# A change to a kernel

A Trainium2 kernel in raw Bass. Each change is traced through the code before it is run; then its result is given, and at the end why.

## The inputs

From the reference program:

~~~python
D_MODEL = 1024
BATCH = 1
SEQ = 1024
DEPTH = 1
GRID_W = 64
CTX_LEN = 256
RET_HEADS = 4
RET_DV = D_MODEL // (2 * RET_HEADS)
RET_DK = RET_DV // 2
HG_HEADS = 4
HG_DV = D_MODEL // (2 * HG_HEADS)
HG_DK = HG_DV
RET_QK_W = RET_HEADS * RET_DK
RET_V_W = RET_HEADS * RET_DV
HG_K_W = HG_HEADS * HG_DK
HG_V_W = HG_HEADS * HG_DV
PROJ_WIDTHS = (RET_QK_W, RET_QK_W, RET_V_W, RET_V_W, HG_K_W, HG_K_W, HG_K_W, HG_V_W, HG_V_W)
PROJ_W = sum(PROJ_WIDTHS)
CHUNK = 64
ROPE_BASE = 10000.0
EPS = 1e-6
N_EXPERTS = 32
TOP_K = 4
D_FF = D_MODEL
SWIGLU_LIMIT = 7.0
SWIGLU_ALPHA = 1.702
MOE_BLOCK = 128
kernel_name = "hybrid_retention_hgrn2_moe_dit"
_drawn_inputs = setup_inputs
def setup_inputs(seed: int = 0) -> dict:
    key = jax.random.key(seed)
    ks = jax.random.split(key, 20)
    f32 = jnp.float32
    sd = D_MODEL ** -0.5
    nrm = lambda k, s: jax.random.normal(k, s, f32)
    return {
        "x": nrm(ks[0], (BATCH, SEQ, D_MODEL)),
        "c": nrm(ks[1], (BATCH, D_MODEL)),
        "ctx": nrm(ks[2], (BATCH, CTX_LEN, D_MODEL)),
        "c_ctx": nrm(ks[3], (D_MODEL,)),
        "w_ada": nrm(ks[4], (DEPTH, D_MODEL, 6 * D_MODEL)) * sd,
        "b_ada": nrm(ks[5], (DEPTH, 6 * D_MODEL)) * 0.02,
        "norm_mix_w": 1.0 + 0.02 * nrm(ks[6], (DEPTH, D_MODEL)),
        "norm_ffn_w": 1.0 + 0.02 * nrm(ks[7], (DEPTH, D_MODEL)),
        "w_in": nrm(ks[8], (DEPTH, D_MODEL, PROJ_W)) * sd,
        "w_out": nrm(ks[9], (DEPTH, D_MODEL, D_MODEL)) * sd,
        "hg_lb": nrm(ks[10], (DEPTH + 1, 2, HG_K_W)) * 0.5,
        "hg_norm_w": 1.0 + 0.02 * nrm(ks[11], (DEPTH, HG_DV)),
        "router_w": nrm(ks[12], (DEPTH, D_MODEL, N_EXPERTS)) * sd,
        "router_b": nrm(ks[13], (DEPTH, N_EXPERTS)) * 0.01,
        "w1": nrm(ks[14], (DEPTH, N_EXPERTS, D_MODEL, 2 * D_FF)) * sd,
        "b1": nrm(ks[15], (DEPTH, N_EXPERTS, 2 * D_FF)) * 0.02,
        "w2": nrm(ks[16], (DEPTH, N_EXPERTS, D_FF, D_MODEL)) * (D_FF ** -0.5),
        "b2": nrm(ks[17], (DEPTH, N_EXPERTS, D_MODEL)) * 0.02,
        "norm_final_w": 1.0 + 0.02 * nrm(ks[18], (D_MODEL,)),
    }
def setup_inputs(seed=0):
    import zlib
    import numpy as np
    out = dict(_drawn_inputs(seed))
    spreads = {}
    factors = {'hg_lb': 2.714,
     'hg_norm_w': 2.982,
     'router_b': 2.855,
     'b1': 6.587,
     'b2': 8.0,
     'norm_final_w': 2.874}
    for name, (base, spread) in spreads.items():
        noise = np.random.default_rng([zlib.crc32(name.encode()), seed]).standard_normal(out[name].shape)
        drawn = base * np.exp(spread * noise) if base else spread * noise
        out[name] = jnp.asarray(drawn.astype(out[name].dtype))
    for name, factor in factors.items():
        out[name] = (out[name] * factor).astype(out[name].dtype)
    return out
~~~

## The kernel

This version passes the check below. Parts that the changes do not touch are left out, as marked.

~~~python
from contextlib import ExitStack
from itertools import accumulate
import numpy as np
import concourse.bass as bass
from concourse import mybir
F32 = mybir.dt.float32
F32R = mybir.dt.float32r
U32 = mybir.dt.uint32
I32 = mybir.dt.int32
ALU = mybir.AluOpType
ACT = mybir.ActivationFunctionType
AX = mybir.AxisListType
P = 128
D = 1024
KT = D // P
CTX, SEQ = 256, 1024
CT, LT = CTX // P, SEQ // P
NT = CT + LT
N = CTX + SEQ
HEADS = 4
# ... lines 21 to 23 left out
NE = 32
TOPK = 4
EPS = 1e-6
CAP = 256
LIMIT = 7.0
PARTS = SEQ // CAP
UNITS = NE + TOPK * SEQ // CAP
SLOTS = 4
WSLOT = 2048
PIECES, RING = 12, 4
SBUF_TOP = 229344
LEVELS = [64, 32, 16, 8, 4, 2, 1]
# ... lines 36 to 38 left out
def constants():
# ... lines 40 to 66 left out
    e, part = np.arange(NE)[:, None], CAP * np.arange(PARTS)[None]
# ... lines 68 to 78 left out
    def wait(self, n=None):
# ... lines 80 to 106 left out
def modulate(nc, m, dram, keep):
    with ExitStack() as ctx:
        t = Machine(nc, ctx).stage(keep)
        TURNS = 3
# ... lines 111 to 122 left out
        part = t.sb("part", [P, 2, 512])
# ... lines 124 to 150 left out
        ident = keep["ident"]
        block = ctx.enter_context(nc.Block())
        @block.sync
        def _(sp):
# ... lines 155 to 176 left out
        def _(act):
# ... lines 178 to 202 left out
        def _(v):
# ... lines 204 to 242 left out
            bias = cols[:, 0:16]
# ... lines 244 to 248 left out
        def _(pe):
# ... lines 250 to 257 left out
            def turn(i):
                pe.wait_ge(normed, i + 1)
                for b in range(2):
# ... lines 261 to 263 left out
                    for k in range(4):
                        tt = pe.transpose(tp[n % TURNS][:, k * P:(k + 1) * P], xt[:, i, (4 * b + k) * P:(4 * b + k + 1) * P], ident[:])
# ... lines 266 to 282 left out
            for j in range(16):
                tt = pe.transpose(pa[:, 2 * j:2 * j + 2], adar[0:2, j // 4, j % 4 * P:(j % 4 + 1) * P], ident[0:2, 0:2])
# ... lines 285 to 292 left out
def hgrn2(nc, m, dram, keep):
    with ExitStack() as ctx:
        t = Machine(nc, ctx).stage(keep)
        HT = LT // 2
        HALF_TILE = LEVELS[0]
        HN = HT * P
        NL = len(LEVELS)
# ... lines 300 to 306 left out
        slots, slots_r, uT, ulo, uhi, ident = keep["slots"], keep["slots_r"], keep["uT"], keep["uT_r"], keep["uhi"], keep["ident"]
        AN = CTX + HN
        at = lambda name, size, offset, dt=F32R: nc.alloc_sbuf_tensor_at(name, [P, size], dt, offset=offset)
        STEP = P + 1
# ... lines 311 to 321 left out
        kdec = [t.sb(f"h_kdec{d}", [P, N]) for d in range(2)]
        ktok0 = t.sb("h_ktok", [P, NT, P])
        ktok = [ktok0[:], kdec[0][:].rearrange("p (i n) -> p i n", n=P)]
# ... lines 325 to 347 left out
        bound = t.sb("h_bound", [P, HEADS, 2, 3])
# ... lines 349 to 369 left out
        tb = [t.ps("h_tb"), po]
        ups = ps + tb
        names = """const_in dve power_set bounds u_high u_low vw_high vw_low v_done v_copied val_in cw_high cw_low z_done z_copied z_sig logf
        q_done q_sig q_ready gw_high gw_low g_done g_copied g_in g_tanh g_sig gate_part gate_ready
        cumulated ahead_set middles keys_ready exped totals dec_ready turned ktok_ready u_done states lev_sum lev_sub lev_exp lev_mul lev_ready s_done
        picked st_ready o_done squared mean_ready root_ready o_ready early_high early_low rows_done rows_taken""".split()
        S = {x: t.sem("h_" + x) for x in names}
# ... lines 377 to 382 left out
        def chunk_used(e, n):
            h, i = divmod(n, 3)
            sem, count = (("z_done", 6 * h + 3), ("z_done", 6 * h + 6), ("q_done", 2 * h + 2))[i]
            e.wait_ge(S[sem], count)
        def values_out(e):
            for i in range(4):
                e.wait_ge(v_out[i], 16 * ((NT - i + 3) // 4))
# ... lines 390 to 395 stand in the diff
            if GROUPS <= n < GROUPS + LT:
                e.wait_ge(S["g_copied"], LT + n - GROUPS + 1)
                return
            h, i = divmod(n if n < GROUPS else n - LT, GROUPS)
            if i < 6:
                e.wait_ge(S["z_copied"], 6 * h + i + 1)
            else:
                e.wait_ge(S["q_ready"], 2 * h + i - 5)
        def key_pieces(h, d):
            return (keyA[d][:], slice(0, AN)), (keyB[h % 2][d][:], slice(AN, N))
        def cum_pieces(h):
            return (cumA[:], slice(0, AN)), (cumB[h % 2][:], slice(AN, N))
        def ahead_pieces(h):
            return tuple((x[:].rearrange("p (i n) -> p i n", n=STEP), part) for x, part in ((aheadA, slice(0, AN)), (aheadB[h % 2], slice(AN, N))))
# ... lines 410 to 413 left out
        def latent_ahead(h, half):
            x = ahead_pieces(h)[half][0]
            return x[:, :, 0:P] if half else x[:, CT:, 0:P]
        def tiles(x):
            return x.rearrange("p (i n) -> p i n", n=P)
        def gate_tanh(h):
            return last_sig[:] if h == HEADS - 1 else kdec[1][:, 0:SEQ]
# ... lines 421 to 425 left out
        def _(sp):
# ... lines 427 to 499 left out
        def _(pe):
            def values(x, which):
                tok = slice(x * P, (x + 1) * P)
                out = ps[x % 4]
                if which[0] == 0:
# ... lines 505 to 507 left out
                for n in which:
# ... lines 509 to 517 left out
            def turned_products(h, i, chunk, a, z):
# ... lines 519 to 524 left out
                out = pj[n % 2][:, 0:z - a]
                for k in range(KT):
                    pe.matmul(out, hi[:, k, :], uhi[:, k, a:z], start=(k == 0), stop=False)
                    pe.matmul(out, lo[:, k, :], uhi[:, k, a:z], start=False, stop=False)
# ... lines 529 to 535 stand in the diff
            def queries(h, j):
                turned_products(h, 6 + j, 2, CTX + j * 512, CTX + (j + 1) * 512).then_inc(S["q_done"], 1)
            def output_gates(x):
                pair, i = divmod(x, LT)
                if pair:
                    group_read(pe, x - 2)
                elif x < 4:
# ... lines 543 to 555 left out
            def early_rows(x):
                if x < 2:
                    pe.wait_ge(S["q_ready"], 2 * HEADS - 1 + x)
# ... lines 559 to 568 left out
                    mm = pe.matmul(out[:], ulo[:, k, tok], early_hi[half][:, c], start=False, stop=(k == KT - 1))
                mm.then_inc(S["rows_done"], 1)
            def turn_keys(h, n):
                d, g = divmod(n, 3)
# ... lines 573 to 593 stand in the diff
                    mm.then_inc(S["u_done"], 1)
            def scores(h, j):
                half, i = divmod(j, HT)
                out = ps[j % 4]
                if j >= 4:
                    pe.wait_ge(S["picked"], 2 * (LT * h + j - 3))
                elif j == 0:
                    pe.wait_ge(S["states"], 2 * (LT + 1) * h + LT + 1)
                elif j == 3:
                    pe.wait_ge(S["states"], 2 * (LT + 1) * (h + 1))
                if i == 0:
                    pe.wait_ge(S["lev_ready"], 2 * h + half + 1)
                pe.matmul(out[:, 0:P], wk[:, NL, i * P:(i + 1) * P], q[:, j * P:(j + 1) * P], start=True, stop=True)
# ... lines 607 to 616 left out
            def output(h, j):
                n = LT * h + j
                if j == 0:
                    pe.wait_ge(S["dec_ready"], 6 * h + 6)
                    pe.wait_ge(S["states"], 2 * (LT + 1) * (h + 1))
                pe.wait_ge(S["picked"], 2 * n + 1)
                pe.wait_ge(S["st_ready"], n + 1)
                if j == HT:
                    pe.wait_ge(S["o_ready"], LT * h + HT)
                at = slice((j % HT) * P, (j % HT + 1) * P)
# ... lines 627 to 639 left out
            for i in range(6):
                gates_of_keys(0, i)
            for x in range(FIRST_ROWS, NT - 2):
                values(x, (0, 1, 2))
            queries(0, 0)
            queries(0, 1)
            for x in range(NT - 2, NT):
                values(x, (0, 1, 2))
            for n in range(6):
                output_gates(n)
# ... lines 650 to 681 stand in the diff
                    queries(h + 1, 1)
# ... lines 683 to 694 stand in the diff
        @block.scalar
        def _(act):
            def high_rows(x):
# ... lines 698 to 700 left out
                act.activation(uhi[:, :, tok], uT[:, :, tok], ACT.Copy).then_inc(S["u_high"], 1)
            def high_values(half):
                act.wait_ge(keep["hv_w_in"][half], 16)
                act.activation(vhi[half][:], slots[2 + half][:], ACT.Copy).then_inc(S["vw_high"], 1)
            def high_chunk(n):
                act.wait_ge(w_in[n % 2], 16 * (n // 2 + 1))
                act.activation(Whi[n % 2], W[n % 2], ACT.Copy).then_inc(S["cw_high"], 1)
            def high_gates(pair):
                act.wait_ge(gw_in[pair], 16)
                act.activation(g_hi[pair][:], g_raw[pair][:], ACT.Copy).then_inc(S["gw_high"], 1)
            def high_early(half):
                act.wait_ge(keep["p_w_in"][half], 16)
                act.wait_ge(S["u_done"], 6 * HEADS)
                act.activation(early_hi[half][:], slots[half][:], ACT.Copy).then_inc(S["early_high"], 1)
            def value(x):
# ... lines 716 to 718 left out
                act.activation(vout[x % 4][:], ps[x % 4][:], ACT.Copy).then_inc(S["v_copied"], 1)
            def output_gate(x):
                act.wait_ge(S["g_done"], x + 1)
                if x >= 2:
# ... lines 723 to 729 stand in the diff
                    act.wait_ge(S["lev_ready"], 2 * h - 1)
                elif h >= 2:
# ... lines 732 to 761 stand in the diff
                    act.activation(qdec[0][:, half * HN:(half + 1) * HN], latent_cum(h, half), ACT.Exp).then_inc(S["exped"], 1)
                for half in range(2):
                    x = ahead_pieces(h)[half][0] if half else ahead_pieces(h)[half][0][:, CT:]
# ... lines 765 to 774 stand in the diff
                if h:
                    act.wait_ge(S["s_done"], LT * h)
                else:
                    act.wait_ge(S["v_done"], NT)
                act.activation(q[:, j * 512:(j + 1) * 512], pj[j][:], ACT.Tanh, scale=0.5).then_inc(S["q_sig"], 1)
            def turned_keys(h, n):
                d, g = divmod(n, 3)
# ... lines 782 to 788 stand in the diff
                if h == HEADS - 1:
                    act.wait_ge(S["lev_ready"], 2 * h)
                act.activation(gate_tanh(h), gate_row, ACT.Tanh, scale=0.5).then_inc(S["g_tanh"], 1)
                act.wait_ge(S["g_tanh"], h + 1)
                act.activation(gate_tanh(h), gate_tanh(h), ACT.Copy, scale=0.5, bias=0.5).then_inc(S["g_sig"], 1)
            def early_rows(x):
                act.wait_ge(S["rows_done"], x + 1)
                if x == 0:
                    act.wait_ge(S["lev_ready"], 2 * (HEADS - 1))
                    act.wait_ge(S["lev_sub"], DIFF * (HEADS - 1))
                    act.wait_ge(S["gate_part"], HEADS)
# ... lines 800 to 802 left out
                act.activation(keep["rqk"][:, row_of(x), :], pj[x % 2][:], ACT.Copy).then_inc(S["rows_taken"], 1)
            def first_level(h, half):
                act.wait_ge(S["s_done"], LT * h + half * HT)
# ... lines 806 to 812 left out
                for i in range(HT):
                    mf, mb = fwd[:, i, 0, HALF_TILE - 1:HALF_TILE], bwd[:, i, 1, 0:1]
                    act.activation(k4[:, i, 0], fwd[:, i, 0], ACT.Exp, scale=-1.0, bias=mf)
                    k = act.activation(k4[:, i, 1], bwd[:, i, 1], ACT.Exp, bias=middle[:, h % 2, 1, half * HT + i:half * HT + i + 1])
# ... lines 817 to 822 left out
            def levels(h, half, which):
                for l in which:
                    if l == 0:
                        first_level(h, half)
                        continue
                    act.wait_ge(S["lev_sub"], DIFF * h + half * DIFF // 2 + 4 * l)
                    for x in (wk, wq):
                        act.activation(x[:, l, :], x[:, l, :], ACT.Exp).then_inc(S["lev_exp"], 1)
            def roots(h, half):
                act.wait_ge(S["o_done"], LT * h + (half + 1) * HT)
                act.wait_ge(S["o_ready"], LT * h)
                for j in range(half * HT, half * HT + HT):
                    if h or j:
                        act.wait_ge(S["squared"], LT * h + j)
                    act.activation(sq[:], po[:, (j % HT) * P:(j % HT + 1) * P], ACT.Square, accum_out=ms[:, j:j + 1]).then_inc(S["squared"], 1)
# ... lines 838 to 843 left out
            high_chunk(0)
# ... lines 845 to 850 left out
            high_chunk(1)
            value(2)
            value(3)
            for i in range(6):
                copy_z(0, i)
# ... lines 856 to 869 stand in the diff
            query_sig(0, 0)
            query_sig(0, 1)
            output_gate(0)
            query_decays(0)
            for n in range(6):
                if n:
                    output_gate(n)
                turned_keys(0, n)
                levels(0, 0, (n,))
            for x in range(6, 2 * LT):
                output_gate(x)
                if x == 6:
# ... lines 882 to 927 stand in the diff
            def levels(h, half, which):
                g.wait_ge(S["s_done"], LT * h + half * HT)
                if h == 0 and half == 0:
                    g.wait_ge(S["v_done"], NT)
                    values_out(g)
                for l in which:
                    hl = LEVELS[l]
                    nb = P // (2 * hl)
                    by_tile = lambda x: x.rearrange("p i (b f n) -> p i b f n", f=2, n=hl)
                    fwd, bwd = by_tile(tiles(latent_cum(h, half))), by_tile(latent_ahead(h, half))
                    k4, q4 = by_tile(tiles(wk[:, l, :])), by_tile(tiles(wq[:, l, :]))
                    mf = fwd[:, :, :, 0, hl - 1:hl].to_broadcast((P, HT, nb, hl))
                    mb = bwd[:, :, :, 1, 0:1].to_broadcast((P, HT, nb, hl))
                    for out, x, y in ((k4[:, :, :, 0], mf, fwd[:, :, :, 0]), (k4[:, :, :, 1], bwd[:, :, :, 1], mb),
                                      (q4[:, :, :, 0], mb, bwd[:, :, :, 0]), (q4[:, :, :, 1], fwd[:, :, :, 1], mf)):
                        g.tensor_tensor(out, x, y, ALU.subtract).then_inc(S["lev_sub"], 1)
            def gates(h):
                g.wait_ge(S["g_sig"], h + 1)
                g.tensor_tensor(gate_row, gate_tanh(h), gate_row, ALU.mult).then_inc(S["gate_part"], 1)
                g.wait_ge(S["gate_part"], h + 1)
                g.tensor_tensor(gate, gate, nw[:].unsqueeze(1).to_broadcast((P, LT, P)), ALU.mult).then_inc(S["gate_ready"], 1)
            def roots(h, half):
                x = ms[:, half * HT:(half + 1) * HT]
                g.wait_ge(S["squared"], LT * h + (half + 1) * HT)
# ... lines 952 to 957 left out
            for h in range(-1, HEADS):
# ... lines 959 to 961 left out
                if h + 1 < HEADS:
                    g.wait_ge(S["cumulated"], 6 * h + 12)
# ... lines 964 to 971 left out
        def _(v):
# ... lines 973 to 985 left out
            def low_chunk(n):
                v.wait_ge(S["cw_high"], n + 1)
                v.tensor_tensor(Wlo[n % 2], W[n % 2], Whi[n % 2].bitcast(F32), ALU.subtract).then_inc(S["cw_low"], 1)
            def low_gates(pair):
                v.wait_ge(S["gw_high"], MADE[pair])
                v.tensor_tensor(g_lo[pair][:], g_raw[pair][:], g_hi[pair][:].bitcast(F32), ALU.subtract).then_inc(S["gw_low"], 1)
# ... lines 992 to 994 left out
            def cumulate(h, d):
                v.wait_ge(S["logf"], 4 * h + 2 * d + 2)
                if d == 0:
                    (a, _), (b, _) = cum_pieces(h)
                    for x in (a[:, 0:HN], a[:, HN:AN], b):
                        v.tensor_tensor_scan(x, scan[:, 0:x.shape[1]], x, 0.0, ALU.mult, ALU.add).then_inc(S["cumulated"], 1)
                    return
                v.wait_ge(S["ahead_set"], 2 + h % 2)
                (a, _), (b, _) = ahead_pieces(h)
                for x in (a[:, 0:HT], a[:, HT:], b):
                    for i in range(x.shape[1]):
                        y = v.tensor_tensor_scan(x[:, i, 1:STEP], scan[:, 0:P], x[:, i, 1:STEP], 0.0, ALU.mult, ALU.add)
                    y.then_inc(S["cumulated"], 1)
            def set_ahead(x):
                v.memset(x[:].rearrange("p (i n) -> p i n", n=STEP)[:, :, 0:1], 0.0).then_inc(S["ahead_set"], 1)
            def keys(h, d):
                v.wait_ge(S["logf"], 4 * h + 2 * d + 2)
                for x, _ in key_pieces(h, d):
                    v.tensor_scalar(x, x, bound[:, h, d, 2:3], bound[:, h, d, 1:2], ALU.mult, ALU.add).then_inc(S["keys_ready"], 1)
            def queries(h, j):
                v.wait_ge(S["q_sig"], 2 * h + j + 1)
                at = slice(j * 512, (j + 1) * 512)
                v.scalar_tensor_tensor(q[:, at], q[:, at], 1.0, pj[j][:], ALU.add, ALU.mult).then_inc(S["q_ready"], 1)
            def middles(h, d):
                v.wait_ge(S["cumulated"], 6 * h + 3 * d + 3)
                for half in range(2):
                    c = (latent_ahead(h, half) if d else tiles(latent_cum(h, half)))[:, :, HALF_TILE - 1 + d]
                    v.tensor_scalar(middle[:, h % 2, d, half * HT:(half + 1) * HT], c, -1.0, None, ALU.mult).then_inc(S["middles"], 1)
            def decayed_keys(h, d):
                middles(h, d)
                v.wait_ge(S["exped"], 6 * h + 1 + 2 * d)
                v.wait_ge(S["keys_ready"], 4 * h + 2 * d + 2)
                for x, part in key_pieces(h, d):
                    v.tensor_tensor(kdec[d][:, part], kdec[d][:, part], x, ALU.mult).then_inc(S["dec_ready"], 1)
            def decayed_queries(h, d):
                v.wait_ge(S["exped"], 6 * h + 5 + d)
                v.wait_ge(S["q_ready"], 2 * h + 2)
                v.tensor_tensor(qdec[d], qdec[d], q, ALU.mult).then_inc(S["dec_ready"], 1)
            def level(h, half, l):
                lo, hl = half * HN, LEVELS[l]
                k0, k1 = (latent_key(h, d, half) for d in range(2))
                at = 4 * NL * h + half * 2 * NL
                if l == 0:
                    v.wait_ge(S["s_done"], LT * h + half * HT)
                    if h == 0 and half == 0:
                        v.wait_ge(S["v_done"], NT)
                    v.tensor_tensor(wk[:, NL, :], k0, k1, ALU.add).then_inc(S["lev_sum"], 1)
                k4 = view(wk[:, l, :], hl)
                v.wait_ge(S["lev_exp"], at + 2 * l + 1)
# ... lines 1044 to 1049 stand in the diff
                v.wait_ge(S["totals"], 4 * h + 4)
                v.wait_ge(S["o_done"], LT * h)
                if h == 0:
                    v.wait_ge(S["g_done"], 2 * LT)
                v.wait_ge(S["u_done"], 6 * h + 3 * d + 3)
                U = lambda i: ups[3 * d + i // 4][:, (i % 4) * P:(i % 4 + 1) * P]
# ... lines 1056 to 1059 left out
                for j in order:
                    to = j + 1 if d == 0 else j - 1
                    s.link(v.scalar_tensor_tensor(x[:, to, :], x[:, j, :], a[:, CT + j:CT + j + 1], U(CT + j), ALU.mult, ALU.add))
                assert s.n == LT + 1
            def pick(h, j):
                n = LT * h + j
                v.wait_ge(S["s_done"], n + 1)
                if n:
                    v.wait_ge(S["st_ready"], n)
                if n >= 2:
                    v.wait_ge(S["o_done"], n - 1)
                v.tensor_tensor(st[j % 2][:], ps[j % 4][:, 0:P], far[:], ALU.mult).then_inc(S["picked"], 1)
                v.tensor_tensor(picked[:], ps[j % 4][:, P:P + NF * FB].rearrange("p (r n) -> p r n", r=NF), masks[:], ALU.mult).then_inc(S["picked"], 1)
                v.wait_ge(S["picked"], 2 * n + 2)
                v.tensor_reduce(near[j % 2][:], picked[:].rearrange("p r n -> p n r"), AX.X, ALU.add).then_inc(S["st_ready"], 1)
            def finish(h, half):
                v.wait_ge(S["root_ready"], 2 * h + half + 1)
                v.wait_ge(S["gate_ready"], h + 1)
                for j in range(half * HT, half * HT + HT):
                    v.scalar_tensor_tensor(gate[:, j, :], po[:, (j % HT) * P:(j % HT + 1) * P], ms[:, j:j + 1], gate[:, j, :], ALU.mult, ALU.mult).then_inc(S["o_ready"], 1)
# ... lines 1080 to 1090 left out
            low_chunk(0)
            for x in range(6, NT):
                low_rows(x)
            low_chunk(1)
            v.memset(power[:], -0.5).then_inc(S["power_set"], 1)
            v.wait_ge(keep["lb_ready"], 2)
            for n, (src, sign) in enumerate([(keep["lb"], 1.0), (keep["oml"], 1.0), (keep["oml"], -1.0)]):
                v.tensor_scalar(bound[:, :, :, n], src[:].rearrange("p (d h) -> p h d", d=2), sign, None, ALU.mult).then_inc(S["bounds"], 1)
            low_chunk(2)
            v.wait_ge(S["bounds"], 3)
            v.wait_ge(S["const_in"], 64)
            for h in range(-1, HEADS):
                now, more = h >= 0, h + 1 < HEADS
                if now:
                    pick(h, 0)
                    pick(h, 1)
                    if more:
# ... lines 1108 to 1161 stand in the diff
def load_row_weights(sp, dram, keep, n, half):
    i = (2 * n + half) % SLOTS
    w = dram["w_in"][0].rearrange("(k p) n -> p k n", p=P)[:, half * (KT // 2):(half + 1) * (KT // 2), ROW_JOBS[n]:ROW_JOBS[n] + 512]
    sp.dma_start(keep["slots"][i][:].rearrange("p (k n) -> p k n", k=KT // 2), w).then_inc(keep["p_w_in"][i], 16)
def project_retention(nc, m, dram, keep):
    with ExitStack() as ctx:
# ... lines 1168 to 1182 left out
        S = {x: t.sem("p_" + x) for x in names}
# ... lines 1184 to 1195 left out
        def _(sp):
# ... lines 1197 to 1222 left out
        def _(g):
            t.clear_stale(g)
        @block.tensor
        def _(pe):
# ... lines 1227 to 1254 left out
        def _(act):
# ... lines 1256 to 1274 left out
        def _(v):
# ... lines 1276 to 1305 left out
            def rotate(i):
                a = keep["rqk"][:, CT + i, :].rearrange("p (g f d) -> p g f d", g=2 * HEADS, f=2)
                to = keep["rqk"][:, CT + i, :].rearrange("p (h q f d) -> p q h f d", h=HEADS, q=2, f=2)
# ... lines 1309 to 1329 left out
def retention(nc, m, dram, keep):
    with ExitStack() as ctx:
# ... lines 1332 to 1344 left out
        tb = [t.ps(f"r_tb{i}") for i in range(2)]
# ... lines 1346 to 1350 left out
        S = {x: t.sem("r_" + x) for x in names}
        o = keep["ret_o"]
        ident = keep["ident"]
# ... lines 1354 to 1357 left out
        def _(sp):
# ... lines 1359 to 1362 left out
        def _(pe):
            def turn_qk(h):
                pe.wait_ge(S["qdT_ready"], 2 * h)
                for g in range(2):
                    for i in range(4):
                        tt = pe.transpose(tb[g][:, i * P:(i + 1) * P], rqk[:, CT + 4 * g + i, h * P:(h + 1) * P], ident[:])
                    tt.then_inc(S["qk_turned"], 1)
            def turn_qd(h):
                pe.wait_ge(S["qd_ready"], h + 1)
                for g in range(2):
                    pe.wait_ge(S["qT_ready"], 2 * h + g + 1)
                    pe.wait_ge(S["kT_ready"], 2 * h + g + 1)
                    for i in range(4):
                        tt = pe.transpose(tb[g][:, i * P:(i + 1) * P], qd[h % 2][:, 4 * g + i, :], ident[:])
                    tt.then_inc(S["qd_turned"], 1)
            def updates(h):
                pe.wait_ge(S["kd_ready"], h + 1)
                if h:
                    pe.wait_ge(S["states_ready"], h)
                for g in range(3):
                    for i in range(4 if g < 2 else 2):
                        mm = pe.matmul(pu[g][:, i * P:(i + 1) * P], kd[h % 2][:, 4 * g + i, :], rv[:, 4 * g + i, h * P:(h + 1) * P], start=True, stop=True)
                    mm.then_inc(S["u_done"], 1)
# ... lines 1386 to 1413 left out
            for h in range(HEADS):
                more = h + 1 < HEADS
# ... lines 1416 to 1427 left out
        def _(g):
            t.clear_stale(g)
        @block.scalar
        def _(act):
            def decayed_keys(h):
                if h >= 2:
                    act.wait_ge(S["u_done"], 3 * (h - 1))
                for b in range(2):
                    d = dcol[:, h, 2 + b:3 + b]
                    act.activation(kd[h % 2][:, 0:CT, b * RDK:(b + 1) * RDK], rqk[:, 0:CT, (HEADS + h) * RDK:(HEADS + h + 1) * RDK], ACT.Copy, scale=d)
                    x = act.activation(kd[h % 2][:, CT:, b * RDK:(b + 1) * RDK], both(h)[:, :, RDK:], ACT.Copy, scale=d)
                x.then_inc(S["kd_ready"], 1)
            def decayed_queries(h):
                if h >= 2:
                    act.wait_ge(S["qd_turned"], 2 * (h - 1))
                for b in range(2):
                    x = act.activation(qd[h % 2][:, :, b * RDK:(b + 1) * RDK], both(h)[:, :, 0:RDK], ACT.Copy, scale=dcol[:, h, b:b + 1])
                x.then_inc(S["qd_ready"], 1)
# ... lines 1446 to 1491 left out
        def _(v):
            c = Steps(v, S["dve"])
            def states(h):
# ... lines 1495 to 1498 left out
                U = lambda b, i: pu[i // 4][b * RDK:(b + 1) * RDK, (i % 4) * P:(i % 4 + 1) * P]
# ... lines 1500 to 1516 left out
            def finish(h, g):
                x = ms[h % 2][:, 4 * g:4 * g + 4]
                v.wait_ge(S["root_ready"], 2 * h + g + 1)
                v.reciprocal(x, x).then_inc(S["inverted"], 1)
                v.wait_ge(S["inverted"], 2 * h + g + 1)
                for j in range(4 * g, 4 * g + 4):
                    v.scalar_tensor_tensor(o[:, h, j, :], po[g][:, (j % 4) * P:(j % 4 + 1) * P], ms[h % 2][:, j:j + 1], gate[:, j, h * P:(h + 1) * P], ALU.mult, ALU.mult).then_inc(S["o_ready"], 1)
# ... lines 1524 to 1534 left out
def route(nc, m, dram, keep):
    with ExitStack() as ctx:
# ... lines 1537 to 1539 left out
        scale, shift = t.sb("o_scale", [P, D]), t.sb("o_shift", [P, D])
# ... lines 1541 to 1567 left out
        pick = t.sb("o_pick", [P, LT, TOPK, NE])
# ... lines 1569 to 1574 left out
        more = t.sb("o_more", [NE, 3, PARTS])
# ... lines 1576 to 1578 left out
        tb = [t.ps(f"o_tb{i}") for i in range(2)]
        py = [t.ps(f"o_py{j}", [P, 2, 512]) for j in range(2)]
# ... lines 1581 to 1585 left out
        S = {n: t.sem("o_" + n) for n in names}
        v_out, sum_out = ([t.sem(f"o_{n}{j}") for j in range(2)] for n in ("v_out", "sum_out"))
        x_in = [t.sem(f"o_x_in{j}") for j in range(XS)]
        ident = keep["ident"]
        b1rows = x[0][:, 0:4 * P].rearrange("p (t q) -> p t q", t=4)
        raw, wlo, whi = keep["slots"], keep["slots_r"], keep["whi"]
        yo, bias = keep["yo"], keep["bias"]
# ... lines 1593 to 1596 left out
        def _(sp):
# ... lines 1598 to 1634 left out
        def _(pe):
            def turn_merged(i):
# ... lines 1637 to 1640 left out
                for n in range(2):
                    for k in range(4):
                        src = keep["ret_o"][:, k, i, :] if n == 0 else keep["hg_o"][:, i, k * P:(k + 1) * P]
                        tt = pe.transpose(tb[n][:, k * P:(k + 1) * P], src, ident[:])
# ... lines 1645 to 1676 left out
            def logits(i):
                pe.wait_ge(S["v_ready"], i + 1)
                pe.wait_ge(S["mlo_ready"], 2 * min(LT, i + 3))
                for n in range(2):
                    for k in range(4):
                        tt = pe.transpose(tb[n][:, k * P:(k + 1) * P], vv[i % 2][:, (4 * n + k) * P:(4 * n + k + 1) * P], ident[:])
# ... lines 1683 to 1728 left out
            for i in range(4):
                tt = pe.transpose(tb[0][:, i * P:(i + 1) * P], b1rows[:, i, :], ident[:])
            tt.then_inc(S["b1_turned"], 1)
        @block.scalar
        def _(act):
# ... lines 1734 to 1782 left out
        def _(v):
# ... lines 1784 to 1920 left out
        def _(g):
# ... lines 1922 to 1933 left out
    for name, tiles in (("rqk", NT), ("rv", NT), ("rg", LT)):
# ... lines 1935 to 1952 left out
def load_piece(sp, dram, keep, raw, i, e):
    w = (dram["w1"] if i < 8 else dram["w2"])[0][e, :, :].rearrange("a (k p) n -> p (a k) n", p=P)
    if i < 8:
        col = (i // 2 % 2) * D + (i // 4) * 512
        w = w[:, i % 2 * (KT // 2):(i % 2 + 1) * (KT // 2), col:col + 512]
        to = raw[:].rearrange("p (k n) -> p k n", k=KT // 2)
    else:
        w = w[:, 2 * (i - 8):2 * (i - 8) + 2, :]
        to = raw[:].rearrange("p (k n) -> p k n", k=2)
    sp.dma_start(to, w).then_inc(keep["w_in"][i], 16)
def experts(nc, m, dram, keep):
    with ExitStack() as ctx:
# ... lines 1965 to 1967 left out
        more = [t.sb_twice(f"e_slot{i}", [P, WSLOT]) for i in range(SLOTS, PIECES)]
        raw = keep["slots"] + [x[0] for x in more]
        wlo = keep["slots_r"] + [x[1] for x in more]
        whi, yo, bias = keep["whi"], keep["yo"], keep["bias"]
# ... lines 1972 to 1990 left out
        tb = [t.ps(f"e_tb{i}") for i in range(2)]
# ... lines 1992 to 1994 left out
        S = {n: t.sem("e_" + n) for n in names}
        total_in = [t.sem(f"e_total_in{i}") for i in range(LT)]
        gath = [t.sem(f"e_gath{i}") for i in range(NB)]
        ident, U, own = keep["ident"], keep["units"], keep["own"]
# ... lines 1999 to 2009 left out
        STEP = {1: [2, 2, 2, 2], 2: [1, 1, 1, 1, 2, 2]}
# ... lines 2011 to 2018 left out
        def _(sp):
# ... lines 2020 to 2054 left out
        def _(g):
# ... lines 2056 to 2133 left out
        def _(pe):
            n_units = units_of(pe)
            def turn(src, at, bank):
                for k in range(4):
                    tt = pe.transpose(tb[bank][:, k * P:(k + 1) * P], src[:, (4 * at + k) * P:(4 * at + k + 1) * P], ident[:])
# ... lines 2139 to 2254 left out
        def _(act):
# ... lines 2256 to 2266 left out
            with act.Fori(0, n_units) as u:
                cnt = count_of(act, u)
                base = u * GROUPS + FIRST
                def body(nb):
                    def part(to, k4, b, g):
# ... lines 2272 to 2329 left out
            def pick(u):
                v.tensor_copy(pick1[0:2 * NE], own[0:2 * NE, bass.ds(u, 1)].to_broadcast((2 * NE, P))).then_inc(S["pick_ready"], 1)
                v.tensor_copy(pick2[2 * NE:], own[2 * NE:, bass.ds(u, 1)].to_broadcast((2 * NE, P))).then_inc(S["pick_ready"], 1)
                v.tensor_copy(bcol[:], keep["b1T"][:, :, bass.ds(expert_of(v, u), 1)].rearrange("p c e -> p (c e)")).then_inc(S["bcol_ready"], 1)
# ... lines 2334 to 2466 left out
            ident=m.sb("ident", [P, P]), const_in=m.sem("const_in"),
# ... lines 2468 to 2508 left out
~~~

## The check

Each version is built for the chip and then run in the instruction-level simulator with its race detector on. The run must end, and the outputs must be finite and agree with the reference within bounds. A version can fail by a data race, a semaphore race, a deadlock, NaN or inf, wrong values, a read of memory that it has not written, or a refusal by the build. The simulator fills memory that was never written with NaN and refuses most reads of bytes that still belong to an earlier tile. The race detector takes semaphore waits and drains, with what follows from them, as order. Queue order serves between TensorE's matmuls and transposes, except in the row-tile case below; on another engine it does not order a compute instruction's write after an earlier compute instruction's read, whatever the distance. It also counts as data races, when nothing orders them, two engines on one PSUM bank and 32-partition quadrant, reads included; two matmuls from different row tiles of one tiling mode into one bank and quadrant; and two Pool instructions in which different Q7 cores both read or both write the same 16 partitions, the cores being counted from each operand's start partition. A wait on an engine's compute instruction covers its earlier compute instructions. Most reads of SBUF or PSUM bytes last written under another tensor's name are refused, padding included.

## Change 1, to the kernel above

~~~diff
--- before.py
+++ after.py
@@ -390,6 +390,11 @@
         def gates_out(e, n):
             for i in range(2):
                 e.wait_ge(g_out[i], 16 * (n // 2))
+        def columns(h, i):
+            d, j = divmod(i, 3)
+            return d, (2, 0, 1)[j] if h and d == 0 else j
+        def turn_bank(n):
+            return tb[n == 4]
         def group(h, i):
             return i if h == 0 else LT + GROUPS * h + i
         def group_read(e, n):
@@ -529,7 +534,7 @@
                     mm = pe.matmul(out, hi[:, k, :], ulo[:, k, a:z], start=False, stop=(k == KT - 1))
                 return mm
             def gates_of_keys(h, i):
-                d, j = divmod(i, 3)
+                d, j = columns(h, i)
                 if h == 0:
                     pe.wait_ge(S["u_low"], RNG[j][1] // P)
                 turned_products(h, i, d, *RNG[j]).then_inc(S["z_done"], 1)
@@ -573,21 +578,21 @@
                 pe.wait_ge(S["dec_ready"], 6 * h + 2 * d + 2)
                 if n == 0:
                     pe.wait_ge(S["states"], 2 * (LT + 1) * h)
-                if n == 1:
+                if n == 4:
                     pe.wait_ge(S["o_ready"], LT * h)
-                pe.wait_ge(S["ktok_ready"], 6 * h + max(0, n - 1))
+                pe.wait_ge(S["ktok_ready"], 6 * h + (0, 1, 2, 3, 3, 4)[n])
                 for i in range(min(4, NT - 4 * g)):
                     c = 4 * g + i
-                    tt = pe.transpose(tb[n % 2][:, i * P:(i + 1) * P], kdec[d][:, c * P:(c + 1) * P], ident[:])
+                    tt = pe.transpose(turn_bank(n)[:, i * P:(i + 1) * P], kdec[d][:, c * P:(c + 1) * P], ident[:])
                 tt.then_inc(S["turned"], 1)
-            def updates(h):
+            def updates(h, which):
                 pe.wait_ge(S["picked"], 2 * LT * h)
                 pe.wait_ge(S["val_in"], 16 * (h + 1))
                 if h == 0:
                     pe.wait_ge(S["g_copied"], LT)
-                for n in range(6):
+                for n in which:
                     d, g = divmod(n, 3)
-                    pe.wait_ge(S["ktok_ready"], 6 * h + n + 1)
+                    pe.wait_ge(S["ktok_ready"], 6 * h + (6 if n == 4 else n + 1))
                     for i in range(min(4, NT - 4 * g)):
                         c = 4 * g + i
                         mm = pe.matmul(ups[n][:, i * P:(i + 1) * P], ktok[d][:, c, :], val[:, c, :], start=True, stop=True)
@@ -650,32 +655,34 @@
                 turn_keys(0, n)
             for x in range(6, LT + 2):
                 output_gates(x)
-            updates(0)
+            updates(0, range(6))
             for x in range(LT + 2, 2 * LT):
                 output_gates(x)
-            gates_of_keys(1, 0)
-            gates_of_keys(1, 1)
+            for i in range(3):
+                gates_of_keys(1, i)
             for h in range(HEADS):
                 more = h + 1 < HEADS
                 for j in range(HT):
                     scores(h, j)
                     if j >= 2:
                         output(h, j - 2)
-                if more:
-                    gates_of_keys(h + 1, 2)
-                else:
+                if not more:
                     early_rows(EARLY_FIRST)
                 for j in range(HT - 2, HT):
                     output(h, j)
                 if more:
                     for i in range(3, 6):
                         gates_of_keys(h + 1, i)
+                    turn_keys(h + 1, 0)
                     queries(h + 1, 0)
+                    turn_keys(h + 1, 1)
                 else:
                     for x in range(EARLY_FIRST + 1, EARLY):
                         early_rows(x)
                 for j in range(HT, LT):
                     scores(h, j)
+                    if more and j == HT:
+                        turn_keys(h + 1, 2)
                     if j >= HT + 2:
                         output(h, j - 2)
                 if more:
@@ -683,12 +690,16 @@
                 for j in range(LT - 2, LT):
                     output(h, j)
                 if more:
-                    for n in range(6):
-                        turn_keys(h + 1, n)
-                    updates(h + 1)
                     if h + 2 < HEADS:
                         gates_of_keys(h + 2, 0)
+                    turn_keys(h + 1, 3)
+                    turn_keys(h + 1, 4)
+                    updates(h + 1, range(3))
+                    turn_keys(h + 1, 5)
+                    updates(h + 1, range(3, 6))
+                    if h + 2 < HEADS:
                         gates_of_keys(h + 2, 1)
+                        gates_of_keys(h + 2, 2)
                     else:
                         for x in range(EARLY_FIRST):
                             early_rows(x)
@@ -723,7 +734,7 @@
                     act.wait_ge(g_out[x % 2], 16 * (x // 2))
                 act.activation(gout[x % 2][:], gate_bank(x)[:, 0:PAIR], ACT.Copy).then_inc(S["g_copied"], 1)
             def copy_z(h, i):
-                d, j = divmod(i, 3)
+                d, j = columns(h, i)
                 a, z = RNG[j]
                 act.wait_ge(S["z_done"], 6 * h + i + 1)
                 if j < 2 and h:
@@ -732,30 +743,30 @@
                     act.wait_ge(S["lev_ready"], 2 * h - 2)
                 to = keyA[d][:, a:z] if j < 2 else keyB[h % 2][d][:]
                 act.activation(to, pj[i % 2][:, 0:z - a], ACT.Copy).then_inc(S["z_copied"], 1)
-            def logs(h):
-                for d in range(2):
-                    act.wait_ge(S["z_copied"], 6 * h + 3 * d + 3)
-                    for x, _ in key_pieces(h, d):
-                        act.activation(x, x, ACT.Sigmoid).then_inc(S["z_sig"], 1)
+            def key_sigmoids(h, d):
+                act.wait_ge(S["z_copied"], 6 * h + 3 * d + 3)
+                for x, _ in key_pieces(h, d):
+                    act.activation(x, x, ACT.Sigmoid).then_inc(S["z_sig"], 1)
+            def key_logs(h, d):
                 if h:
                     act.wait_ge(S["lev_sub"], DIFF * (h - 1) + DIFF // 2)
                 if h == 1:
                     gates_out(act, 2 * LT)
-                for d in range(2):
-                    act.wait_ge(S["z_sig"], 4 * h + 2 * d + 2)
-                    for (x, _), (to, _), (ahead, _) in zip(key_pieces(h, d), cum_pieces(h), ahead_pieces(h)):
-                        act.activation(ahead[:, :, 1:STEP] if d else to, tiles(x) if d else x, ACT.Ln, scale=bound[:, h, d, 1:2], bias=bound[:, h, d, 0:1]).then_inc(S["logf"], 1)
-            def key_decays(h):
-                act.wait_ge(S["cumulated"], 6 * h + 3)
+                act.wait_ge(S["z_sig"], 4 * h + 2 * d + 2)
+                for (x, _), (to, _), (ahead, _) in zip(key_pieces(h, d), cum_pieces(h), ahead_pieces(h)):
+                    act.activation(ahead[:, :, 1:STEP] if d else to, tiles(x) if d else x, ACT.Ln, scale=bound[:, h, d, 1:2], bias=bound[:, h, d, 0:1]).then_inc(S["logf"], 1)
+            def key_decays(h, d):
+                act.wait_ge(S["cumulated"], 6 * h + 3 * d + 3)
+                if d:
+                    act.wait_ge(S["gate_part"], h)
+                    for x, part in ahead_pieces(h):
+                        act.activation(tiles(kdec[1][:, part]), x[:, :, 0:P], ACT.Exp).then_inc(S["exped"], 1)
+                    return
                 act.wait_ge(S["u_done"], 6 * h)
                 for x, part in cum_pieces(h):
                     for i, to in enumerate(range(part.start, part.stop, P)):
                         k = act.activation(kdec[0][:, to:to + P], tiles(x)[:, i], ACT.Exp, scale=-1.0, bias=tiles(x)[:, i, P - 1:P])
                 k.then_inc(S["exped"], 1)
-                act.wait_ge(S["cumulated"], 6 * h + 6)
-                act.wait_ge(S["gate_part"], h)
-                for x, part in ahead_pieces(h):
-                    act.activation(tiles(kdec[1][:, part]), x[:, :, 0:P], ACT.Exp).then_inc(S["exped"], 1)
             def query_decays(h):
                 act.wait_ge(S["o_done"], LT * h)
                 for half in range(2):
@@ -765,10 +776,12 @@
                     for i in range(HT):
                         k = act.activation(tiles(qdec[1])[:, half * HT + i], x[:, i, 0:P], ACT.Exp, scale=-1.0, bias=x[:, i, P:STEP])
                 k.then_inc(S["exped"], 1)
-            def totals(h):
-                for x, part in cum_pieces(h):
+            def totals(h, d):
+                if d == 0:
+                    act.wait_ge(S["states"], 2 * (LT + 1) * h)
+                for x, part in () if d else cum_pieces(h):
                     act.activation(total[:, 0, part.start // P:part.stop // P], tiles(x)[:, :, P - 1], ACT.Exp).then_inc(S["totals"], 1)
-                for x, part in ahead_pieces(h):
+                for x, part in ahead_pieces(h) if d else ():
                     act.activation(total[:, 1, part.start // P:part.stop // P], x[:, :, P], ACT.Exp).then_inc(S["totals"], 1)
             def query_sig(h, j):
                 act.wait_ge(S["q_done"], 2 * h + j + 1)
@@ -782,7 +795,7 @@
                 m_ = min(4, NT - 4 * g)
                 act.wait_ge(S["turned"], 6 * h + max(3, n + 1) if d else 6 * h + n + 1)
                 act.wait_ge(S["u_done"], 6 * h)
-                act.activation(ktok[d][:, 4 * g:4 * g + m_, :], tb[n % 2][:, 0:m_ * P].rearrange("p (i n) -> p i n", i=m_), ACT.Copy).then_inc(S["ktok_ready"], 1)
+                act.activation(ktok[d][:, 4 * g:4 * g + m_, :], turn_bank(n)[:, 0:m_ * P].rearrange("p (i n) -> p i n", i=m_), ACT.Copy).then_inc(S["ktok_ready"], 1)
             def gate_sig(h):
                 act.wait_ge(S["g_in"], 16 * (h + 1))
                 act.wait_ge(S["turned"], 6 * (h + 1))
@@ -856,14 +869,19 @@
                 if i == 4:
                     high_chunk(2)
             act.wait_ge(S["bounds"], 3)
-            logs(0)
+            for d in range(2):
+                key_sigmoids(0, d)
+            for d in range(2):
+                key_logs(0, d)
             value(4)
             value(5)
-            key_decays(0)
+            for d in range(2):
+                key_decays(0, d)
             value(6)
             high_gates(1)
             value(7)
-            totals(0)
+            for d in range(2):
+                totals(0, d)
             value(8)
             high_gates(0)
             value(9)
@@ -882,46 +900,65 @@
                     levels(0, 0, (6,))
                 if x == LT + 2:
                     high_chunk(3)
+            copy_z(1, 0)
             gate_sig(0)
             for h in range(HEADS):
                 more = h + 1 < HEADS
                 if more:
                     high_chunk(3 * h + 4)
-                    for i in range(2):
+                    for i in range(1, 3):
                         copy_z(h + 1, i)
+                    key_sigmoids(h + 1, 0)
+                    key_logs(h + 1, 0)
                 else:
                     for x in range(EARLY_FIRST):
                         early_rows(x)
                 for l in range(NL):
                     levels(h, 1, (l,))
+                    if more and l == 0:
+                        key_decays(h + 1, 0)
+                    if more and l == 1:
+                        copy_z(h + 1, 3)
+                        high_chunk(3 * h + 5)
+                    if more and l == 2:
+                        copy_z(h + 1, 4)
                     if l == 3:
                         roots(h, 0)
-                    if more and l in (0, 1, 3, 5):
-                        copy_z(h + 1, (2, 3, None, 4, None, 5)[l])
-                    elif not more and l in (1, 3, 5):
+                    if more and l == 4:
+                        totals(h + 1, 0)
+                        copy_z(h + 1, 5)
+                    if more and l >= 5:
+                        turned_keys(h + 1, l - 5)
+                    if not more and l in (1, 3, 5):
                         early_rows(EARLY_FIRST + l // 2)
-                    if more and l == 4:
-                        high_chunk(3 * h + 5)
                 if more:
-                    logs(h + 1)
-                    key_decays(h + 1)
+                    key_sigmoids(h + 1, 1)
+                    turned_keys(h + 1, 2)
+                    key_logs(h + 1, 1)
+                    if h + 2 < HEADS:
+                        high_chunk(3 * h + 6)
                     query_sig(h + 1, 0)
+                    key_decays(h + 1, 1)
+                    first_level(h + 1, 0)
                 elif EARLY > EARLY_FIRST + 3:
                     early_rows(EARLY - 1)
                 roots(h, 1)
                 if more:
                     query_sig(h + 1, 1)
+                    turned_keys(h + 1, 3)
+                    levels(h + 1, 0, (1,))
+                    turned_keys(h + 1, 4)
+                    levels(h + 1, 0, (2,))
+                    turned_keys(h + 1, 5)
+                    totals(h + 1, 1)
                     if h + 2 < HEADS:
-                        high_chunk(3 * h + 6)
-                    query_decays(h + 1)
-                    totals(h + 1)
-                    for n in range(6):
-                        turned_keys(h + 1, n)
-                        levels(h + 1, 0, ((), (0,), (), (1,), (), (2,))[n])
-                    if h + 2 == HEADS:
+                        copy_z(h + 2, 0)
+                    else:
                         high_early(0)
                         high_early(1)
-                    levels(h + 1, 0, range(3, NL))
+                    levels(h + 1, 0, (3,))
+                    query_decays(h + 1)
+                    levels(h + 1, 0, range(4, NL))
                     gate_sig(h + 1)
         @block.gpsimd
         def _(g):
@@ -1044,6 +1081,8 @@
                 v.tensor_tensor(k4[:, :, 0], k4[:, :, 0], view(k0, hl)[:, :, 0], ALU.mult).then_inc(S["lev_mul"], 1)
                 v.tensor_tensor(k4[:, :, 1], k4[:, :, 1], view(k1, hl)[:, :, 1], ALU.mult).then_inc(S["lev_mul"], 1)
                 v.wait_ge(S["lev_exp"], at + 2 * l + 2)
+                if l == 0:
+                    v.wait_ge(S["q_ready"], 2 * h + half + 1)
                 v.tensor_tensor(wq[:, l, :], wq[:, l, :], q[:, lo:lo + HN], ALU.mult).then_inc(S["lev_ready" if l == NL - 1 else "lev_mul"], 1)
             def states(h, d):
                 s = Steps(v, S["states"], 2 * (LT + 1) * h + (LT + 1) * d)
@@ -1108,54 +1147,65 @@
                         low_chunk(3 * h + 4)
                     pick(h, 2)
                     pick(h, 3)
+                    if more:
+                        cumulate(h + 1, 0)
                     for l in range(NL):
                         level(h, 1, l)
+                        if more and l == 0:
+                            keys(h + 1, 0)
+                        if more and l == 1:
+                            decayed_keys(h + 1, 0)
+                        if l == 2 and more:
+                            low_chunk(3 * h + 5)
                         if l == 4:
                             finish(h, 0)
-                        if l == 5 and more:
-                            low_chunk(3 * h + 5)
                     pick(h, HT)
-                if more:
-                    cumulate(h + 1, 0)
+                    pick(h, HT + 1)
+                elif more:
+                    cumulate(0, 0)
+                    keys(0, 0)
                 if h == 0:
                     v.wait_ge(S["g_done"], 2 * LT)
                     set_ahead(aheadB[1])
-                if now:
-                    pick(h, HT + 1)
-                    pick(h, HT + 2)
                 if more:
                     cumulate(h + 1, 1)
                 if now:
+                    pick(h, HT + 2)
                     pick(h, HT + 3)
-                if more:
-                    keys(h + 1, 0)
-                    decayed_keys(h + 1, 0)
+                if more and now:
                     keys(h + 1, 1)
                     decayed_keys(h + 1, 1)
-                    if now:
-                        queries(h + 1, 0)
-                        finish(h, 1)
-                        queries(h + 1, 1)
-                        if h + 2 < HEADS:
-                            low_chunk(3 * h + 6)
-                    else:
-                        low_gates(1)
-                        low_gates(0)
-                        queries(0, 0)
-                        queries(0, 1)
-                    decayed_queries(h + 1, 0)
-                    decayed_queries(h + 1, 1)
+                    if h + 2 < HEADS:
+                        low_chunk(3 * h + 6)
+                    queries(h + 1, 0)
                     for l in range(NL):
                         level(h + 1, 0, l)
+                        if l == 1:
+                            finish(h, 1)
+                            queries(h + 1, 1)
                         if l == 4 and h + 2 == HEADS:
                             low_early(0)
                             low_early(1)
-                        if now and l == NL - 2:
+                        if l == NL - 2:
                             states(h + 1, 0)
-                    if not now:
-                        low_chunk(3)
-                        states(0, 0)
+                    decayed_queries(h + 1, 0)
+                    decayed_queries(h + 1, 1)
                     states(h + 1, 1)
+                elif more:
+                    decayed_keys(0, 0)
+                    keys(0, 1)
+                    decayed_keys(0, 1)
+                    low_gates(1)
+                    low_gates(0)
+                    queries(0, 0)
+                    queries(0, 1)
+                    decayed_queries(0, 0)
+                    decayed_queries(0, 1)
+                    for l in range(NL):
+                        level(0, 0, l)
+                    low_chunk(3)
+                    states(0, 0)
+                    states(0, 1)
                 else:
                     finish(h, 1)
 ROW_JOBS = [O_RQ, O_RV, O_RG]
~~~

### Trace

1. Hunks in order.
   - New `columns` (for h≥1, d=0 takes ranges 2,0,1) and `turn_bank` (po only for n==4, else `h_tb`).
   - `gates_of_keys` uses `columns`.
   - `turn_keys` gets new banks, `turn_keys` and `updates` get new `ktok_ready` counts, and `updates` takes `which`.
   - PE main loop: key groups 0-2 of the next head go before the loop, turns 0-2 inside it, turns 3-5 and the updates after it.
   - `copy_z` uses `columns`.
   - `logs` is split into `key_sigmoids` and `key_logs`. `key_decays` and `totals` are split by d, with a new `states` wait.
   - `turned_keys` takes the bank from `turn_bank`.
   - Act prologue and main loop are reordered.
   - `level` gains a `q_ready` wait.
   - Vector main loop is reordered.
   No tile is added.

2. Ranges. For h≥1, i=0 writes `keyB[h%2][0]`, and i=1,2 write the two keyA ranges. The last of the three still gives `z_copied` 6h+3, which `key_sigmoids(h, 0)` waits for, and `z_done` 6h+3 still frees chunk 0. The guards go by j: keyA waits for `lev_ready` 2h-1 (half 0 of h-1), keyB for 2h-2 (all of h-2). For `copy_z(h+2, 0)` the count is 2h+2, which is head h complete. These fit the new order.

3. `copy_z(1, 0)` has no such wait. Could keyB[1] lie over value-output staging? The allocation lines are left out. Act has passed `levels(0, 0, (6,))` by then, whose `lev_sub` wait follows Pool's `values_out(g)`. `z_done` 7 follows every output gate matmul. Gate stores were not awaited before the old keyB copy either; `gates_out` stood later in `logs`. The reorder takes away no printed order here.

4. pj banks, head 1: `group(1, 0)` = 16, so it waits for group 14, i.e. `g_copied` 8+14-8+1 = 15. i=1 waits for 16. i=2 waits for group 16, giving `z_copied` 7, which is `copy_z(1, 0)` placed before the Act loop. Later heads: i=0 waits for `q_ready` 2(h+1)+1, i=1 for the second half, i=2 for `z_copied` of `copy_z(h+2, 0)`. All producers exist, and their order is checked in step 8.

5. Turn banks. Turns 0,1,2,3,5 share `h_tb`. Their `ktok_ready` waits are 0,1,2,3 and, for 5, 4, so each waits for the copy of the previous user. Turn 0 also waits for `states` 18h, since the old ups[4] is this bank. Turn 4 uses po and waits for `o_ready` LT*h, after the previous head's `finish`, which itself follows the roots. Updates: n=4 writes `h_tb` and waits for ktok 6, past turn 5's copy. n=5 writes po and also waits for 6. n=0..3 write ps and wait for `picked` 16h and ktok n+1. The next `scores(h, 0)` waits for states d=0 (ps[0..2]), and j==3 waits for both. No bank is left unguarded.

6. kdec and ktok. `key_decays(h+1, 0)` overwrites kdec[0], which is ktok[1]: it waits for `u_done` 6(h+1), all updates of head h. `turned_keys` n≥3 rewrites it after `turned` ≥ 6h+3. kdec[1] waits for `gate_part` h+1, the last reader of the gate tanh there; its earlier PE reads were covered by `gate_sig`'s `turned` wait. Closed.

7. Same-engine WAR on Act: `key_logs(h+1, 0)` rewrites cumA, which Act read in `query_decays(h)`, `totals(h, ...)` and `first_level(h, 0)`. Queue order does not count. `copy_z(h+1, 1)` has j=0 and waits for `lev_ready` 2h+1. Vector's level 6 waited for the `lev_exp` of Act's level 6, which follows `query_decays(h)` and `totals(h, 1)` in the new order. A wait covers earlier instructions, so all are ordered. Pool reads are covered by `lev_sub` DIFF*h + DIFF/2. aheadA is the same. cumB and aheadB of the other parity were last read in head h-1. `total[:, 0]` at l==4 waits for `states` 18(h+1), the readers of head h. Closed.

8. Deadlock, head h=0, first half.
   - Vector: picks 0-3, then `cumulate(1, 0)` needs logf 6. Act reaches it after copies 1 and 2 (PE has z 7,8,9 issued; z 9 needs only z_copied 7) and before `levels(0, 1, (0,))`. Good.
   - `key_decays(1, 0)` needs cumulated 9, done before level 0. `decayed_keys(1, 0)` after level 1 needs exped 7, given after Act's level 0.
   - `copy_z(1, 3)` needs z_done 10: PE emits it after output 3, needing pick 3, already done.
   - `high_chunk(5)` needs chunk 3 used: z_done 9. `low_chunk(5)` comes at Vector l==2, after Act's l==1.
   - PE groups 4 and 5 wait for z_copied 9 and 10. Turn 0 needs dec_ready 8. Act copies it at l==5. `queries(1, 0)` needs z_copied 11. Turn 1 then needs ktok 7, and Act copies it at l==6. Scores 4 then needs lev_ready 2, which Vector gives independently.

9. Second half. Turn 2 sits after scores(4); Act copies it, then `key_logs(1, 1)`. Vector has passed picks 4 and 5. Pick 5 needs scores(5) and o_done 4. `cumulate(1, 1)` then needs logf 8. Scores 6 needs pick 3 and scores 7 needs pick 4, so PE stalls only at output 5 or 6 until Vector passes `cumulate(1, 1)`. Act's `key_logs` needs neither. `high_chunk(6)` needs chunk 4 used, z_done 12. `query_sig(1, 0)` needs all scores; picks 6 and 7 are not needed for scores(7). Then exped 9, `decayed_keys(1, 1)`, `low_chunk(6)`, `queries(1, 0)` follow.

10. Tail. Level 0 uses `first_level(1, 0)`, whose middles Vector wrote inside `decayed_keys(1, 0)` and `decayed_keys(1, 1)` before any dependent wait. PE passes output 7, then `gates_of_keys(2, 0)` (q_ready 3, chunk 6 low), then turn 3. Act: roots, query_sig 1, turned 3, level 1. Vector level 1 then permits `finish(0, 1)`. Turn 4 waits for that; Act's level 1 precedes turned 4, so no cycle. Updates 0-2, turn 5, totals follow. `states(1, 0)` comes after level 5, needing totals 8 and u_done 9; Act gives totals before levels 3-5. `query_decays(1)` needs only o_done 8. For the last head, `high_early` needs u_done 24, whose chain includes turned 5 and ktok. No printed cycle.

11. A remaining question: the Sync and Pool orders are left out. If Sync issued the next gate load (which may wait for `finish(h, 1)`) before chunk 3h+6, the new order `low_chunk(3 * h + 6)` before `finish` could lock. The lines are missing, so this stays a risk. Pool's visible wait for cumulated 6h+12 is met without its later work.

12. Values. Counts in exped (1,3,5,6), dec_ready (2,4,6) and totals (4 per head) keep their order. Is q read early by level 0, now that queries come just before? `v.wait_ge(S["q_ready"], 2 * h + half + 1)` closes it; half 1 is awaited before `level(h, 1, 0)` uses it. Scores read q only after lev_ready. `keys(h+1, 0)` inside `level(h, 1)` writes keyA and the other-parity keyB, while half 1 reads `keyB[h%2]`. `set_ahead(aheadB[1])` still precedes `cumulate(1, 1)` and follows the `gates_out` wait through logf.

13. Weighing: every printed access and chain closes. The riskiest new access is turn 4 and update 5 in po, closed by `o_ready` LT*h and ktok 6. What is left is the unseen Sync order. The forecast is a pass.

Verdict before the run: it passes the check (chance of passing: 80 in 100).

### Result

The version passed the check. It also gave the right result on a Trainium2 chip.

## Why change 1 passed

A near version failed with a data race:

~~~text
RaceCondition: Single-core race (core 0)
READ(slot3) without proper synchronization with prior op WRITE(slot3) which is DVE instruction #245, but this READ is only synchronized with DVE instructions through #241.
Prior Instruction I-5268 : DVE TensorScalarPtr wait:S[h_q_sig]>=3 out=[dt.float32@slot3_set:[[2048, 128], [1, 512]]] in=[dt.float32@slot3_set:[[2048, 128], [1, 512]], 1, dt.float32@h_pj0_set:[[512, 128], [1, 512]]] op0=AluOpType.add reverse0=False op1=AluOpType.mult reverse1=False apply_transpose=False is_tensor_scalar_addr=False is_scalar_tensor_tensor=True is_tensor_tensor_scan=False negate_second_output=False  update:S[h_q_ready]++1
[cut]
~~~

From that version to this one:

~~~diff
--- before.py
+++ after.py
@@ -1082,4 +1082,6 @@
                 v.tensor_tensor(k4[:, :, 1], k4[:, :, 1], view(k1, hl)[:, :, 1], ALU.mult).then_inc(S["lev_mul"], 1)
                 v.wait_ge(S["lev_exp"], at + 2 * l + 2)
+                if l == 0:
+                    v.wait_ge(S["q_ready"], 2 * h + half + 1)
                 v.tensor_tensor(wq[:, l, :], wq[:, l, :], q[:, lo:lo + HN], ALU.mult).then_inc(S["lev_ready" if l == NL - 1 else "lev_mul"], 1)
             def states(h, d):
~~~

The change moves `decayed_queries(h + 1, 0)` and `decayed_queries(h + 1, 1)` behind the level loop. In the old order their `v.wait_ge(S["q_ready"], 2 * h + 2)` stood between `queries` and `level`, and so also ordered the level multiplies that read `q`. Now `queries(h + 1, 0)` is followed directly by `level(h + 1, 0, 0)`, whose `wq` multiply reads `q[:, 0:512]` on the same engine.

The added `v.wait_ge(S["q_ready"], 2 * h + half + 1)` restores that order: for head 1, half 0, the count is 3, which is the increment of `queries(1, 0)`. Levels 1 to 6 stand behind it, and `scores` follows through `lev_ready`.

The near version lacks only this wait. Its message names the writer I-5268, with `S[h_q_sig]>=3` and an update of `h_q_ready`, so it is `queries(1, 0)`, DVE #245; the read was synchronized only through #241. The reader is cut; likely it is the level-0 `wq` multiply.

The rule comes from the message and from the Trainium skill's VectorE page: the DRAIN does not make a same-engine read-after-write safe. That this pair would read stale values on the chip is not run.

The trace in hindsight. The forecast was right. Step 12 decided it, closing the early read of `q` with the same line that the near version lacks, though step 13 ranked turn 4 as riskier.

Step 9 is false twice. "Scores 6 needs pick 3 and scores 7 needs pick 4": the wait `2 * (LT * h + j - 3)` gives `picked` 6 and 8, so pick 2 and pick 3. "output 5 or 6": pick 5 precedes `cumulate(1, 1)`, so only output 6 stalls.

Step 8, "independently": level 6 needs Act's level 6, which stands behind `turned_keys(h + 1, 0)` and so PE's turn 0; there is still no cycle.

Steps 3 and 11 rested on left-out allocation and Sync lines; the pass settles both doubts for the simulator.

To carry over. When a reorder moves an instruction group that carries a wait behind other readers of the same buffer, look for each Vector read that relied on that wait for a write on its own queue, and check that it now has a completion wait with the right count.
